# A change to a kernel

A Trainium2 kernel in Tile. Each change is traced through the code before it is run; then its result is given, and at the end why.

## The inputs

From the reference program:

~~~python
D_MODEL = 1024
BATCH = 1
SEQ = 512
DEPTH = 2
HEAD_DIM = 64
SC_WIDTH = 512
SC_TAPS = 3
DA_HEADS = 8
DA_WIDTH = DA_HEADS * HEAD_DIM
DA_PAIRS = ((128, 1), (512, 4), (2048, 16))
CC_WIDTH = 512
CC_TAPS = 31
SB_HEADS = 8
SB_WIDTH = SB_HEADS * HEAD_DIM
BLOCK_Q = 128
D_FF = 2816
FFN_TAPS = 3
REL_BUCKETS = 32
REL_MAX_DIST = 2048
EPS = 1e-6
N_EVEN = (DEPTH + 1) // 2
N_ODD = DEPTH // 2
EVEN_IN = 3 * SC_WIDTH + 3 * DA_WIDTH
EVEN_MIX = SC_WIDTH + DA_WIDTH
ODD_IN = 2 * CC_WIDTH + 3 * SB_WIDTH
ODD_MIX = CC_WIDTH + SB_WIDTH
kernel_name = "hybrid_shortconv_dilated_conformer_stickbreak"
_drawn_inputs = setup_inputs
def setup_inputs(seed: int = 0) -> dict:
    key = jax.random.key(seed)
    ks = jax.random.split(key, 20)
    nrm = lambda k, shape, scale: jax.random.normal(k, shape, jnp.float32) * scale
    return {
        "x": nrm(ks[0], (BATCH, SEQ, D_MODEL), 1.0),
        "norm_g": 1.0 + nrm(ks[1], (DEPTH, 4, D_MODEL), 0.05),
        "rel_bias": nrm(ks[2], (REL_BUCKETS, DA_HEADS), 0.5),
        "w_in_even": nrm(ks[3], (N_EVEN, D_MODEL, EVEN_IN), D_MODEL ** -0.5),
        "w_out_even": nrm(ks[4], (N_EVEN, EVEN_MIX, D_MODEL), EVEN_MIX ** -0.5),
        "w_sc": nrm(ks[5], (N_EVEN, SC_TAPS, SC_WIDTH), SC_TAPS ** -0.5),
        "w_in_odd": nrm(ks[6], (N_ODD, D_MODEL, ODD_IN), D_MODEL ** -0.5),
        "w_out_odd": nrm(ks[7], (N_ODD, ODD_MIX, D_MODEL), ODD_MIX ** -0.5),
        "w_cc": nrm(ks[8], (N_ODD, CC_TAPS, CC_WIDTH), CC_TAPS ** -0.5),
        "b_cc": nrm(ks[9], (N_ODD, CC_WIDTH), 0.02),
        "ln_cc_g": 1.0 + nrm(ks[10], (N_ODD, CC_WIDTH), 0.05),
        "ln_cc_b": nrm(ks[11], (N_ODD, CC_WIDTH), 0.02),
        "w_up": nrm(ks[12], (DEPTH, D_MODEL, 2 * D_FF), D_MODEL ** -0.5),
        "w_ffn_conv": nrm(ks[13], (DEPTH, FFN_TAPS, D_FF), FFN_TAPS ** -0.5),
        "b_ffn_conv": nrm(ks[14], (DEPTH, D_FF), 0.02),
        "w_down": nrm(ks[15], (DEPTH, D_FF, D_MODEL), D_FF ** -0.5),
    }
def setup_inputs(seed=0):
    import zlib
    import numpy as np
    out = dict(_drawn_inputs(seed))
    spreads = {}
    factors = {'b_cc': 3.66, 'ln_cc_b': 7.483, 'b_ffn_conv': 3.616}
    for name, (base, spread) in spreads.items():
        noise = np.random.default_rng([zlib.crc32(name.encode()), seed]).standard_normal(out[name].shape)
        drawn = base * np.exp(spread * noise) if base else spread * noise
        out[name] = __import__('jax').numpy.asarray(drawn.astype(out[name].dtype))
    for name, factor in factors.items():
        out[name] = (out[name] * factor).astype(out[name].dtype)
    return out
~~~

## The kernel

This version passes the check below.

~~~python
import math
from contextlib import ExitStack
import concourse.bass as bass
import concourse.tile as tile
from concourse import mybir
from concourse.masks import make_identity
from concourse._compat import with_exitstack
F32 = mybir.dt.float32
F32R = mybir.dt.float32r
BF16 = mybir.dt.bfloat16
AF = mybir.ActivationFunctionType
ALU = mybir.AluOpType
PSUM = bass.MemoryType.PSUM
DRAM = bass.MemoryType.DRAM
P = 128
S = 512
NT = S // P
D = 1024
KD = D // P
DFF = 2816
NF = DFF // P
ROUNDS = ((0, 8), (8, 7), (15, 7))
NH = 8
HD = 64
EPS = 1e-6
NEG = -1e30
TW = 640
NB_T4 = 25
NB_T2 = 7
NB_RBC = 2
NB_WR = 4
NB_WH = 6
NWARM = 10
NG = 2
NPART = 3
LN_AT = (("a", 7, 1), ("b", 7, 1), ("b", 7, 3), ("o", 15), ("o", 21))
C_AT = 1
Q_EVEN = (2, 1.5, 1.5, 1.5, 1.5, 1.5, 1.5, 1.4)
Q_ODD = (3.5, 3, 2, 1, 1, 1, 1, 1)
PRE_FILL = 6
POOL_CONV = (1, 3)
NB_CP = 2
O_PRE = ("g1", "a1", "q0", "k0")
O_LATE = ("g0", "a0")
O_FIRST = ("c1", "q0", "c0", "c3")
O_FILL = ("v", "q1", "c2", "q2", "q3")
PART_K = ((4, 5), (6,))
W_STEP = (0.0, 0.0)
POOL_W = (0.0, 0.5)
W_PRE = (1.0, 0.55)
W_UNIT = (2.0, 2.2)
MANUAL = {mybir.EngineType.PE}
VO_NG = 0
VO_SC = VO_NG + 64
VO_CC = VO_SC + 12
VO_BCC = VO_CC + 124
VO_LNG = VO_BCC + 4
VO_LNB = VO_LNG + 4
VO_FC = VO_LNB + 4
VO_FB = VO_FC + 132
VW = VO_FB + 44
def o_col(n):
    return {"a": 0, "g": 4, "q": 8, "k": 12}[n[0]] + int(n[1])
@with_exitstack
def trunk_kernel(ctx, tc, xT, vecs, relb, onehot, lnc, maskb,
                 w1e, wve, woe, w1o, wvo, woo, wup, wd0, wd1, wd2, outT):
    nc = tc.nc
    wdn = (wd0, wd1, wd2)
    cpool = ctx.enter_context(tc.tile_pool(name="cpool", bufs=1))
    wpool = ctx.enter_context(tc.tile_pool(name="wpool", bufs=1))
    big = ctx.enter_context(tc.tile_pool(name="big", bufs=1))
    tmp = ctx.enter_context(tc.tile_pool(name="tmp", bufs=1))
    sml = ctx.enter_context(tc.tile_pool(name="sml", bufs=4))
    psd = ctx.enter_context(tc.tile_pool(name="psd", bufs=1, space=PSUM))
    dram = ctx.enter_context(tc.tile_pool(name="dram", bufs=1, space=DRAM))
    cnt = [0]
    last_v = [None]
    last_a = [None]
    due_w = [0.0, 0.0]
    def nm(s):
        cnt[0] += 1
        return f"{s}{cnt[0]}"
    def T4(shape=(P, 2, S), dt=F32R, n="t4"):
        return big.tile(list(shape), dt, tag="t4", name=nm(n), bufs=NB_T4)
    def T2(n="t2", shape=(P, S), dt=F32):
        return tmp.tile(list(shape), dt, tag="t2", name=nm(n), bufs=NB_T2)
    def PB(n="ps"):
        return psd.tile([P, S], F32, tag="ps", name=nm(n), bufs=8)
    def SM(n, w=NT):
        return sml.tile([P, w], F32, tag=n, name=nm(n))
    def vc(i):
        return vec[:, i:i + 1]
    HV = ((0, 0, S // 2), (1, S // 2, S))
    warm = cpool.tile([P, S], BF16, name="warm")
    nc.gpsimd.memset(warm, 0.0)
    wps = PB("warm")
    for _ in range(NWARM):
        nc.tensor.matmul(wps, warm[:, 0:P], warm, start=True, stop=True)
    vec = cpool.tile([P, VW], F32, name="vec")
    nc.scalar.dma_start(vec, vecs)
    x_t = [cpool.tile([P, S], F32, name=f"x{k}") for k in range(KD)]
    def load_x(ks):
        for k in ks:
            nc.sync.dma_start(x_t[k], xT[k])
    ident = cpool.tile([P, P], F32, name="ident")
    make_identity(nc, ident)
    identb = cpool.tile([P, P], BF16, name="identb")
    nc.vector.tensor_copy(identb, ident)
    onesd = cpool.tile([P, 1], F32, name="onesd")
    nc.vector.memset(onesd, 1.0 / D)
    onesc = cpool.tile([P, 1], F32, name="onesc")
    nc.vector.memset(onesc, 1.0 / 512)
    mhalf = cpool.tile([P, NT], F32, name="mhalf")
    nc.vector.memset(mhalf, -0.5)
    rb_sb = cpool.tile([32, NH], F32, name="rb_sb")
    nc.gpsimd.dma_start(rb_sb, relb)
    oh_sb = T4((32, TW), F32, "oh")
    nc.gpsimd.dma_start(oh_sb, onehot)
    lc_sb = T4((1, TW), F32, "lc")
    nc.gpsimd.dma_start(lc_sb, lnc)
    one8 = cpool.tile([1, NH], F32, name="one8")
    nc.vector.memset(one8, 1.0)
    mk_sb = cpool.tile([P, P], BF16, name="mk_sb")
    mk_f = T2("mkf", (P, P))
    nc.gpsimd.dma_start(mk_f, maskb)
    nc.vector.tensor_copy(mk_sb, mk_f)
    def wsplit(raw, wh, wl, sl):
        last_a[0] = nc.scalar.copy(wh[:, sl], raw[:, sl]).ins
        due_w[0] += due_w[1]
        if due_w[0] >= 1:
            due_w[0] -= 1
            nc.gpsimd.tensor_tensor(wl[:, sl], raw[:, sl], wh[:, sl].bitcast(F32), op=ALU.subtract)
        else:
            last_v[0] = nc.vector.tensor_tensor(wl[:, sl], raw[:, sl], wh[:, sl].bitcast(F32),
                                                op=ALU.subtract).ins
    def walloc(n):
        raw = wpool.tile([P, n], F32, tag="wr", name=nm("wr"), bufs=NB_WR)
        wh = wpool.tile([P, n], F32R, tag="wh", name=nm("wh"), bufs=NB_WH)
        wl = wpool.tile([P, n], F32R, tag="wl", name=nm("wl"), bufs=NB_WH)
        return raw, wh, wl
    def wchunk(src, n):
        raw, wh, wl = walloc(n)
        nc.sync.dma_start(raw, src)
        wsplit(raw, wh, wl, slice(0, n))
        return wh, wl
    def kview(w):
        return w.rearrange("p (k c) -> p k c", c=P)
    def wtile(src, nk):
        wh, wl = wchunk(src, nk * P)
        return kview(wh), kview(wl)
    def mm3(ps, ah, al, bh, bl, first, last):
        nc.tensor.matmul(ps, ah, bh, start=first, stop=False)
        nc.tensor.matmul(ps, ah, bl, start=False, stop=False)
        nc.tensor.matmul(ps, al, bh, start=False, stop=last)
    def kstep(ps, w, k, r, first, last, c0=0, c1=S):
        mm3(ps[:, c0:c1], w[0][:, k], w[1][:, k], r[:, 0, c0:c1], r[:, 1, c0:c1], first, last)
    def mm_tile(ps, w, rhs, nk, c0=0, c1=S):
        for k in range(nk):
            kstep(ps, w, k, rhs[k], k == 0, k == nk - 1, c0, c1)
    def split(dst_h, dst_l, src):
        last_a[0] = nc.scalar.copy(dst_h, src).ins
        last_v[0] = nc.vector.tensor_tensor(dst_l, src, dst_h.bitcast(F32), op=ALU.subtract).ins
    def col_sum(accs, ones, t0=0, t1=NT):
        ps = PB("st")
        for t in range(t0, t1):
            for i, a in enumerate(accs):
                nc.tensor.matmul(ps[:, t:t + 1], a[:, t * P:(t + 1) * P], ones,
                                 start=(i == 0), stop=(i == len(accs) - 1))
        return ps
    def rsq(col, ps, t0=0, t1=NT):
        c0 = SM("c0")
        nc.vector.tensor_scalar(c0[:, t0:t1], ps[:, t0:t1], EPS, None, ALU.add)
        nc.gpsimd.tensor_tensor(col[:, t0:t1], c0[:, t0:t1], mhalf[:, t0:t1], ALU.pow)
    def bcast(col, t0=0, t1=NT):
        ps = PB("bc")
        for t in range(t0, t1):
            nc.tensor.matmul(ps[:, t * P:(t + 1) * P], col[:, t:t + 1].broadcast_to([P, P]), ident,
                             start=True, stop=True)
        return ps
    def ng(l, i, k):
        return vc(VO_NG + (l * 4 + i) * KD + k)
    def RBC():
        return tmp.tile([P, S], F32, tag="rbc", name=nm("rbc"), bufs=NB_RBC)
    class Norm:
        def __init__(self):
            self.us = [T4(n="u") for _ in range(KD)]
            self.col = SM("col")
            self.bc = RBC()
    def make_u(nr, l, i, k, c0, c1):
        g, u, x = ng(l, i, k), nr.us[k], x_t[k]
        nc.scalar.activation(u[:, 0, c0:c1], x[:, c0:c1], AF.Copy, scale=g)
        nc.vector.scalar_tensor_tensor(u[:, 1, c0:c1], x[:, c0:c1], g, u[:, 0, c0:c1].bitcast(F32),
                                       op0=ALU.mult, op1=ALU.subtract)
    def sqadd(acc, y, k, c0, c1):
        if k == 0:
            nc.scalar.activation(acc[:, c0:c1], y[:, c0:c1], AF.Square)
            return None
        sq = T2("sq")
        nc.scalar.activation(sq[:, c0:c1], y[:, c0:c1], AF.Square)
        nc.vector.tensor_tensor(acc[:, c0:c1], acc[:, c0:c1], sq[:, c0:c1], op=ALU.add)
    def first_stats(nr):
        acc = T2("acc")
        for k in range(KD):
            if k == 0:
                nc.gpsimd.tensor_tensor(acc, x_t[k], x_t[k], op=ALU.mult)
            else:
                sq = T2("sq")
                nc.gpsimd.tensor_tensor(sq, x_t[k], x_t[k], op=ALU.mult)
                nc.gpsimd.tensor_tensor(acc, acc, sq, op=ALU.add)
        r = Stage(nr.col, [acc], onesd, None, nr.bc)
        nr.late = (r.sums, r.cast)
    def first_group(srcs):
        nr = Norm()
        ws = [walloc(KD * P) for _ in srcs]
        hs = (slice(0, KD * P // 2), slice(KD * P // 2, KD * P))
        order = [("x", 0), ("w", 0), ("w", 1), ("x", 1), ("w", 2), ("w", 3), ("x", 2), ("x", 3)]
        for what, i in order:
            if what == "x":
                load_x([i])
                make_u(nr, 0, 0, i, 0, S)
            else:
                nc.sync.dma_start(ws[i][0][:, hs[0]], srcs[i][:, hs[0]])
                wsplit(*ws[i], hs[0])
        for i in range(4):
            nc.sync.dma_start(ws[i][0][:, hs[1]], srcs[i][:, hs[1]])
            load_x([4 + i])
            wsplit(*ws[i], hs[1])
            make_u(nr, 0, 0, 4 + i, 0, S)
        pss = [PB("sg") for _ in srcs]
        group(pss, [(kview(w[1]), kview(w[2])) for w in ws], nr, None)
        first_stats(nr)
        return nr, pss
    def half_x(l, i_post, ys, bc, hv, nr, nxt):
        _, c0, c1 = HV[hv]
        for k in range(KD):
            y, x = ys[k], x_t[k]
            nc.vector.scalar_tensor_tensor(y[:, c0:c1], y[:, c0:c1], ng(l, i_post, k), bc[:, c0:c1],
                                           op0=ALU.mult, op1=ALU.mult)
            nc.gpsimd.tensor_tensor(x[:, c0:c1], x[:, c0:c1], y[:, c0:c1], op=ALU.add)
            if nxt:
                make_u(nr, nxt[0], nxt[1], k, c0, c1)
            else:
                nc.sync.dma_start(outT[k][:, c0:c1], x[:, c0:c1])
    class Stage:
        def __init__(self, col, accs, ones, hv, bc=None):
            self.col, self.accs, self.ones, self.bc = col, accs, ones, bc
            self.t = (0, NT) if hv is None else (HV[hv][1] // P, HV[hv][2] // P)
        def sums(self):
            rsq(self.col, col_sum(self.accs, self.ones, *self.t), *self.t)
        def cast(self):
            pb = bcast(self.col, *self.t)
            if self.bc is not None:
                sl = slice(self.t[0] * P, self.t[1] * P)
                nc.scalar.copy(self.bc[:, sl], pb[:, sl])
            return pb
    def xsq(acc, hv):
        for k in range(KD):
            sqadd(acc, x_t[k], k, *HV[hv][1:])
    def transition(l, i_post, ys, post_half, nxt, srcs):
        ws = [wtile(s, KD) for s in srcs]
        col = SM("pcol")
        nr, acc = Norm(), T2("acc")
        pss = [PB("sg") for _ in srcs]
        box = {}
        a0 = post_half(0, None)
        s0 = Stage(col, a0, onesd, 0)
        a1 = post_half(1, s0.sums)
        s1 = Stage(col, a1, onesd, 1)
        bc0 = s0.cast()
        half_x(l, i_post, ys, bc0, 0, nr, nxt)
        r0, r1 = Stage(nr.col, [acc], onesd, 0, nr.bc), Stage(nr.col, [acc], onesd, 1, nr.bc)
        def second():
            half_x(l, i_post, ys, s1.cast(), 1, nr, nxt)
            xsq(acc, 0)
        group(pss, ws, nr, 0, {1: s1.sums, 4: second})
        group(pss, ws, nr, 1, {4: r0.sums, 7: r0.cast})
        xsq(acc, 1)
        nr.late = (r1.sums, r1.cast)
        return nr, pss
    def finish(l, i_post, ys, post_half):
        col = SM("pcol")
        s0 = Stage(col, post_half(0, None), onesd, 0)
        s1 = Stage(col, post_half(1, s0.sums), onesd, 1)
        half_x(l, i_post, ys, s0.cast(), 0, None, None)
        s1.sums()
        half_x(l, i_post, ys, s1.cast(), 1, None, None)
    def group(pss, ws, nr, hv, hooks={}):
        c0, c1 = (0, S) if hv is None else HV[hv][1:]
        for k in range(KD):
            if k in hooks:
                hooks[k]()
            for ps, w in zip(pss, ws):
                kstep(ps, w, k, nr.us[k], k == 0, k == KD - 1, c0, c1)
    def ytiles():
        ts = [T4((P, 2, S), F32, "y") for _ in range(KD // 2)]
        return [ts[k // 2][:, k % 2] for k in range(KD)]
    def last_proj(wsrc, rhs, nk, evac, ys):
        acc = T2("acc")
        for m in range(KD - NG):
            w = wtile(wsrc[m], nk)
            ps = PB("pp")
            mm_tile(ps, w, rhs, nk)
            evac(m, ps, 0, S)
            sqadd(acc, ys[m], m, 0, S)
        ws = [wtile(wsrc[m], nk) for m in range(KD - NG, KD)]
        pss = [PB("pp") for _ in range(NG)]
        def half(hv, hook):
            _, c0, c1 = HV[hv]
            for i in range(NG):
                mm_tile(pss[i], ws[i], rhs, nk, c0, c1)
                if i == 0 and hook:
                    hook()
                m = KD - NG + i
                evac(m, pss[i], c0, c1)
                if i < NG - 1:
                    sqadd(acc, ys[m], m, c0, c1)
                else:
                    sq = T2("sq")
                    nc.scalar.activation(sq[:, c0:c1], ys[m][:, c0:c1], AF.Square)
                    last = sq
            return [acc, last]
        return half
    def ffn_tile(l, j, pg, pu, bc):
        cw = [vc(VO_FC + (l * NF + j) * 3 + q) for q in range(3)]
        gs = T2("gs")
        nc.vector.tensor_tensor(gs, pg, bc, op=ALU.mult)
        c = T2("c")
        nc.scalar.activation(c, gs, AF.Identity, bias=vc(VO_FB + l * NF + j), scale=cw[2])
        nc.vector.scalar_tensor_tensor(c[:, 1:S], gs[:, 0:S - 1], cw[1], c[:, 1:S],
                                       op0=ALU.mult, op1=ALU.add)
        nc.vector.scalar_tensor_tensor(c[:, 2:S], gs[:, 0:S - 2], cw[0], c[:, 2:S],
                                       op0=ALU.mult, op1=ALU.add)
        nc.scalar.activation(c, c, AF.Silu)
        nc.gpsimd.tensor_tensor(c, c, bc, op=ALU.mult)
        f = T2("f")
        nc.vector.tensor_tensor(f, pu, c, op=ALU.mult)
        a = T4(n="act")
        split(a[:, 0], a[:, 1], f)
        return a
    def ffn(l, nr, pre, ys):
        def up(j, hooks=(None, None)):
            pg, pu = PB("pg"), PB("pu")
            mm_tile(pg, wtile(wup[l, j], KD), nr.us, KD)
            if hooks[0]:
                hooks[0]()
            mm_tile(pu, wtile(wup[l, NF + j], KD), nr.us, KD)
            if hooks[1]:
                hooks[1]()
            return pg, pu
        for r, (j0, nj) in enumerate(ROUNDS):
            acts = []
            for j in range(j0, j0 + nj):
                if j < 2:
                    if j == 0:
                        third = up(2, nr.late)
                    pg, pu = pre[2 * j], pre[2 * j + 1]
                elif j == 2:
                    pg, pu = third
                else:
                    pg, pu = up(j)
                acts.append(ffn_tile(l, j, pg, pu, nr.bc))
            if r < 2:
                for m in range(KD):
                    ps = PB("pp")
                    mm_tile(ps, wtile(wdn[r][l, m], nj), acts, nj)
                    if r == 0:
                        nc.scalar.copy(ys[m], ps)
                    else:
                        nc.vector.tensor_tensor(ys[m], ys[m], ps, op=ALU.add)
        def evac(m, ps, c0, c1):
            nc.vector.tensor_tensor(ys[m][:, c0:c1], ys[m][:, c0:c1], ps[:, c0:c1], op=ALU.add)
        return last_proj(wdn[2][l], acts, ROUNDS[2][1], evac, ys)
    def copy_evac(ys):
        def evac(m, ps, c0, c1):
            nc.scalar.copy(ys[m][:, c0:c1], ps[:, c0:c1])
        return evac
    def proj_steps(src, us, out):
        w = wtile(src, KD)
        ps = PB("pj")
        for k in range(KD):
            kstep(ps, w, k, us[k], k == 0, k == KD - 1)
            yield
        out(ps)
    def v_steps(src, us, col, vs):
        pss = [PB("pv") for _ in range(NT)]
        for q in range(4):
            wh, wl = wchunk(src[q], 1024)
            wh = wh.rearrange("p (k c) -> p k c", c=512)
            wl = wl.rearrange("p (k c) -> p k c", c=512)
            for kk in range(2):
                k = 2 * q + kk
                for t in range(NT):
                    sl = slice(t * P, (t + 1) * P)
                    mm3(pss[t], us[k][:, 0, sl], us[k][:, 1, sl], wh[:, kk], wl[:, kk],
                        k == 0, k == KD - 1)
                    yield
        for t in range(NT):
            v = T4((P, NH, 2, HD), F32R, "v")
            pv = pss[t].rearrange("p (h d) -> p h d", d=HD)
            nc.scalar.activation(v[:, :, 0], pv, AF.Copy, scale=col[:, t:t + 1])
            nc.vector.scalar_tensor_tensor(v[:, :, 1], pv, col[:, t:t + 1], v[:, :, 0].bitcast(F32),
                                           op0=ALU.mult, op1=ALU.subtract)
            vs.append(v.rearrange("p h a d -> p h (a d)"))
    def run_all(g):
        for _ in g:
            pass
    class Filler:
        def __init__(self, tick=None):
            self.q, self.cur, self.tick = [], None, tick
        def add(self, g):
            self.q.append(g)
        def take(self, n):
            while n > 0:
                if self.cur is None:
                    if not self.q:
                        return
                    self.cur = self.q.pop(0)
                try:
                    next(self.cur)
                    n -= 1
                    if self.tick:
                        self.tick()
                except StopIteration:
                    self.cur = None
        def drain(self):
            self.take(1 << 30)
    def qk_evac(ps, bc, scale, dst):
        o = T4(n="qk")
        if bc is None:
            split(o[:, 0], o[:, 1], ps)
        else:
            t = T2("qk")
            if scale is None:
                nc.vector.tensor_tensor(t, ps, bc, op=ALU.mult)
            else:
                nc.vector.scalar_tensor_tensor(t, ps, scale, bc, op0=ALU.mult, op1=ALU.mult)
            split(o[:, 0], o[:, 1], t)
        dst.append(o)
    def PT():
        a, b, c = T4(n="pt"), T4(n="pt"), T4((P, 2, 2, S // 2), n="pt")
        return (a, b), c
    def pt_split(pts, ps, i):
        isl = slice(i * P, (i + 1) * P)
        m = min(i + 1, 2)
        v = ps[:, 0:m * P].rearrange("p (j t) -> p j t", t=P)
        split(pts[0][0][:, 0:m, isl], pts[0][1][:, 0:m, isl], v)
        if i >= 2:
            m = i - 1
            v = ps[:, 2 * P:(i + 1) * P].rearrange("p (j t) -> p j t", t=P)
            csl = slice((i - 2) * P, (i - 1) * P)
            split(pts[1][:, 0, 0:m, csl], pts[1][:, 1, 0:m, csl], v)
    def pt_rhs(pts, j, a):
        if j < 2:
            return pts[0][a][:, j, j * P:S]
        return pts[1][:, a, j - 2, (j - 2) * P:S // 2]
    def attention(steps_a, vs, filler, quota, qks, mix, lag=2, hooks={}):
        pend = []
        state = {}
        def do_b():
            h, i, L = pend.pop(0)
            n = (i + 1) * P
            if i == 0:
                state[h] = PT()
            ps = PB("tp")
            for j in range(i + 1):
                nc.tensor.transpose(out=ps[:, j * P:(j + 1) * P], in_=L[:, j * P:(j + 1) * P], identity=ident)
            pt_split(state[h], ps, i)
        def do_c(h):
            pts = state.pop(h)
            pr, par = divmod(h, 2)
            po = PB("po")
            for j in range(NT):
                for a in range(2):
                    nc.tensor.matmul(po[:, j * P:S], vs[j][:, h], pt_rhs(pts, j, a),
                                     start=(j == 0 and a == 0), stop=(j == NT - 1 and a == 1))
            if par == 0:
                state["y", pr] = T2("yt")
            yt = state["y", pr]
            lo = T2("pvlo")
            nc.scalar.copy(lo[0:HD], po[HD:P])
            nc.vector.tensor_tensor(yt[par * HD:(par + 1) * HD], po[0:HD], lo[0:HD], op=ALU.add)
            if par == 1:
                y = T4(n="yb")
                split(y[:, 0], y[:, 1], yt)
                mix[4 + pr] = y
        seq = []
        units = [(h, i) for h in range(NH) for i in range(NT)]
        for n, (h, i) in enumerate(units):
            seq.append(("a", h, i))
            if n >= lag:
                ph, pi = units[n - lag]
                seq.append(("b", ph, pi))
                if pi == C_AT and ph > 0:
                    seq.append(("c", ph - 1, 0))
        for ph, pi in units[-lag:]:
            seq.append(("b", ph, pi))
        seq.append(("c", NH - 1, 0))
        for op, h, i in seq:
            if (op, h, i) in hooks:
                hooks[op, h, i]()
            if op == "a":
                if h % 2 == 0 and i == 0 and h > 0:
                    while len(qks[h // 2]) < 2:
                        filler.take(1)
                pend.append((h, i, steps_a(h, i, *qks[h // 2])))
            elif op == "b":
                do_b()
            else:
                if h == 0:
                    while len(vs) < NT:
                        filler.take(1)
                do_c(h)
            state["f"] = state.get("f", 0.0) + quota(h, op)
            n = int(state["f"])
            state["f"] -= n
            filler.take(n)
    def mixer_even(nr, pre):
        us, col, bc = nr.us, nr.col, nr.bc
        mix = [None] * KD
        vs = []
        qks = [[] for _ in range(NH // 2)]
        def qk(pr):
            yield from proj_steps(w1e[12 + pr], us, lambda ps: qk_evac(ps, bc, 0.125, qks[pr]))
            yield from proj_steps(w1e[16 + pr], us, lambda ps: qk_evac(ps, bc, None, qks[pr]))
        g = qk(1)
        for hook in nr.late:
            for _ in range(KD // 2):
                next(g)
            hook()
        run_all(g)
        fl = Filler()
        fl.add(v_steps(wve, us, col, vs))
        qk_evac(pre[0], bc, 0.125, qks[0])
        qk_evac(pre[1], bc, None, qks[0])
        zb = dram.tile([NH, P, TW], F32, name="zb")
        zr = dram.tile([NH, TW], F32, name="zr")
        fr = T4((NH, TW), F32, "fr")
        for c0, cn in ((0, 512), (512, TW - 512)):
            ps = PB("fb")
            nc.tensor.matmul(ps[0:NH, 0:cn], rb_sb, oh_sb[:, c0:c0 + cn], start=True, stop=False)
            nc.tensor.matmul(ps[0:NH, 0:cn], one8, lc_sb[:, c0:c0 + cn], start=False, stop=True)
            nc.scalar.copy(fr[:, c0:c0 + cn], ps[0:NH, 0:cn])
        nc.gpsimd.dma_start(zr, fr)
        zs = []
        def load_z(h):
            nc.gpsimd.dma_start(zb[h], zr[h:h + 1].broadcast_to([P, TW]))
            if h % 2 == 0:
                load_z.t = T4((P, 2, S), F32, "zt")
            src = zb[h].rearrange("p w -> (p w)")[P - 1:P - 1 + P * (TW - 1)]
            src = src.rearrange("(p w) -> p w", w=TW - 1)[:, 0:S]
            nc.gpsimd.dma_start(load_z.t[:, h % 2], src)
            zs.append(load_z.t[:, h % 2])
        for h in range(4):
            load_z(h)
        fl.drain()
        def sc(j, given=None):
            st = {}
            def put(name):
                def f(ps):
                    if name == "gb":
                        c = st["c"]
                        nc.gpsimd.tensor_tensor(c, c, bc, op=ALU.mult)
                        ff = T2("scf")
                        nc.vector.tensor_tensor(ff, ps, c, op=ALU.mult)
                        y = T4(n="ya")
                        split(y[:, 0], y[:, 1], ff)
                        mix[j] = y
                        return
                    t = T2(name)
                    nc.vector.tensor_tensor(t, ps, bc, op=ALU.mult)
                    st[name] = t
                    if name == "xa":
                        gc = st["gc"]
                        nc.gpsimd.tensor_tensor(t, t, gc, op=ALU.mult)
                        cw = [vc(VO_SC + j * 3 + q) for q in range(3)]
                        c = T2("scc")
                        nc.scalar.activation(c, t, AF.Copy, scale=cw[2])
                        nc.vector.scalar_tensor_tensor(c[:, 1:S], t[:, 0:S - 1], cw[1], c[:, 1:S],
                                                       op0=ALU.mult, op1=ALU.add)
                        nc.vector.scalar_tensor_tensor(c[:, 2:S], t[:, 0:S - 2], cw[0], c[:, 2:S],
                                                       op0=ALU.mult, op1=ALU.add)
                        st["c"] = c
                return f
            if given:
                put("gc")(given[0])
                put("xa")(given[1])
            else:
                yield from proj_steps(w1e[4 + j], us, put("gc"))
                yield from proj_steps(w1e[8 + j], us, put("xa"))
            yield from proj_steps(w1e[j], us, put("gb"))
        fl.add(sc(0, pre[2:4]))
        for g in (qk(2), sc(1), qk(3), sc(2), sc(3)):
            fl.add(g)
        def step_a(h, i, q, k):
            if i == 0:
                if h >= 2 and h + 2 < NH:
                    load_z(h + 2)
                step_a.mx, step_a.nmx, step_a.den, step_a.rden = SM("mx"), SM("nmx"), SM("den"), SM("rden")
            mx, nmx, den, rden = step_a.mx, step_a.nmx, step_a.den, step_a.rden
            rs = slice((h % 2) * HD, (h % 2 + 1) * HD)
            n = (i + 1) * P
            isl = slice(i * P, n)
            ps = PB("s")
            mm3(ps[:, 0:n], q[rs, 0, isl], q[rs, 1, isl], k[rs, 0, 0:n], k[rs, 1, 0:n], True, True)
            L = T2("L")
            nc.vector.tensor_tensor_reduce(
                out=L[:, 0:n], in0=ps[:, 0:n], in1=zs[h][:, S - n:S], scale=1.0, scalar=-3e38,
                op0=ALU.add, op1=ALU.max, accum_out=mx[:, i:i + 1])
            nc.vector.tensor_scalar(nmx[:, i:i + 1], mx[:, i:i + 1], -1.0, None, ALU.mult)
            nc.scalar.activation(L[:, 0:n], L[:, 0:n], AF.Exp, bias=nmx[:, i:i + 1],
                                 accum_out=den[:, i:i + 1])
            nc.vector.reciprocal(rden[:, i:i + 1], den[:, i:i + 1])
            nc.vector.tensor_scalar(L[:, 0:n], L[:, 0:n], rden[:, i:i + 1], None, ALU.mult)
            return L
        attention(step_a, vs, fl, lambda h, op: Q_EVEN[h], qks, mix)
        fl.drain()
        return mix
    def mixer_odd(nr, pre):
        us, col, bc = nr.us, nr.col, nr.bc
        mix = [None] * KD
        vs = []
        qks = [[] for _ in range(NH // 2)]
        banks = dict(zip(O_PRE, pre))
        def src(n):
            return w1o[o_col(n)]
        def proj(n):
            if n in banks:
                return
            w = wtile(src(n), KD)
            ps = PB("pj")
            for k in range(KD):
                kstep(ps, w, k, us[k], k == 0, k == KD - 1)
                yield
            banks[n] = ps
        for n, hook in zip(O_LATE, nr.late):
            run_all(proj(n))
            hook()
        ones = tmp.tile([P, S], F32, tag="rbc", name="ones", bufs=NB_RBC)
        nc.gpsimd.memset(ones, 1.0)
        scol, ncol = SM("scol"), SM("ncol")
        nc.vector.tensor_scalar(scol, col, 0.125, None, ALU.mult)
        nc.vector.tensor_scalar(ncol, col, -0.125, None, ALU.mult)
        gps = [T4((P, 2, S), F32, "gp") for _ in range(2)]
        ats = [T4((P, 2, S), F32, "ca") for _ in range(2)]
        gp = [gps[j // 2][:, j % 2] for j in range(4)]
        accs = [ats[j // 2][:, j % 2] for j in range(4)]
        def glu(j, pg, pa):
            sg = T2("sg")
            nc.vector.tensor_tensor(sg, pg, bc, op=ALU.mult)
            nc.scalar.activation(sg, sg, AF.Sigmoid)
            g, acc = gp[j], accs[j]
            nc.vector.tensor_tensor(g, pa, bc, op=ALU.mult)
            nc.gpsimd.tensor_tensor(g, g, sg, op=ALU.mult)
            def cw(q):
                return vc(VO_CC + j * 31 + q)
            if j in POOL_CONV:
                aops.extend(conv_act(acc, g, cw, j))
            else:
                ops.extend(conv(acc, g, cw, j))
        def conv(out, g, cw, j):
            box = []
            def tap0():
                box.append(PB("cv"))
                nc.vector.tensor_scalar(box[0], g, cw(30), vc(VO_BCC + j), ALU.mult, ALU.add)
            def tap(d):
                return lambda: nc.vector.scalar_tensor_tensor(
                    box[0][:, d:S], g[:, 0:S - d], cw(30 - d), box[0][:, d:S],
                    op0=ALU.mult, op1=ALU.add)
            return [tap0] + [tap(d) for d in range(1, 31)] + [lambda: nc.vector.tensor_copy(out, box[0])]
        def conv_act(acc, g, cw, j):
            def tap0():
                nc.scalar.activation(acc, g, AF.Identity, bias=vc(VO_BCC + j), scale=cw(30))
            def tap(d):
                def f():
                    pr = tmp.tile([P, S], F32, tag="cp", name=nm("cp"), bufs=NB_CP)
                    nc.scalar.activation(pr[:, 0:S - d], g[:, 0:S - d], AF.Copy, scale=cw(30 - d))
                    nc.gpsimd.tensor_tensor(acc[:, d:S], acc[:, d:S], pr[:, 0:S - d], op=ALU.add)
                return f
            return [tap0] + [tap(d) for d in range(1, 31)]
        ops, aops = [], []
        due = [0.0, 0.0]
        def weave(n):
            for i, (q, after) in enumerate(((ops, last_v), (aops, last_a))):
                due[i] += n[i]
                while due[i] >= 1 and q:
                    due[i] -= 1
                    with tc.issue_after(after[0]):
                        q.pop(0)()
        def ga(j):
            yield from proj(f"g{j}")
            yield from proj(f"a{j}")
            glu(j, banks[f"g{j}"], banks[f"a{j}"])
        def qk(pr):
            for n, b in ((f"q{pr}", None), (f"k{pr}", bc)):
                yield from proj(n)
                qk_evac(banks[n], b, None, qks[pr])
        def item(n):
            if n == "v":
                return v_steps(wvo, us, col, vs)
            return (ga if n[0] == "c" else qk)(int(n[1]))
        due_w[1] = POOL_W[0]
        for n in O_FIRST:
            for _ in item(n):
                weave(W_PRE)
        due_w[1] = POOL_W[1]
        fl = Filler(lambda: weave(W_STEP))
        for n in O_FILL:
            fl.add(item(n))
        def step_a(h, i, q, k):
            rs = slice((h % 2) * HD, (h % 2 + 1) * HD)
            n = (i + 1) * P
            isl = slice(i * P, n)
            ps = PB("z")
            mm3(ps[:, 0:n], q[rs, 0, isl], q[rs, 1, isl], k[rs, 0, 0:n], k[rs, 1, 0:n], True, False)
            nc.tensor.matmul(ps[:, isl], identb, mk_sb, start=False, stop=True)
            b, g = T2("b"), ps
            nc.scalar.activation(b[:, 0:n], ps[:, 0:n], AF.Sigmoid, scale=scol[:, i:i + 1])
            last_a[0] = nc.scalar.activation(g[:, 0:n], ps[:, 0:n], AF.Sigmoid, scale=ncol[:, i:i + 1]).ins
            r = g[:, 0:n][:, ::-1]
            nc.vector.tensor_tensor_scan(r, r, ones[:, 0:n], 1.0, ALU.mult, ALU.mult)
            last_v[0] = nc.vector.tensor_tensor(b[:, 0:n - 1], b[:, 0:n - 1], g[:, 1:n], op=ALU.mult).ins
            weave(W_UNIT)
            return b
        def quota(h, op):
            return Q_ODD[h]
        pss, wts = [], []
        def parts():
            wts.extend(wtile(woo[m], KD) for m in range(NPART))
            pss.extend(PB("pp") for m in range(NPART))
            for ks in PART_K:
                for m in range(NPART):
                    for k in ks:
                        while mix[k] is None:
                            yield
                        kstep(pss[m], wts[m], k, mix[k], k == 4, False)
                        yield
        fl.add(parts())
        def total(ts, n):
            t = T2(n)
            nc.vector.tensor_tensor(t, ts[0], ts[1], op=ALU.add)
            nc.vector.tensor_tensor(t, t, ts[2], op=ALU.add)
            nc.vector.tensor_tensor(t, t, ts[3], op=ALU.add)
            return t
        st = {}
        def ln0():
            weave((1000, 1000))
            st["a"] = total(accs, "asum")
        def ln1():
            ms = col_sum([st["a"]], onesc)
            st["m"] = SM("mcol")
            nc.vector.tensor_copy(st["m"], ms[:, 0:NT])
        def ln2():
            mbc = bcast(st["m"])
            sqs = []
            for j in range(4):
                nc.vector.tensor_tensor(accs[j], accs[j], mbc, op=ALU.subtract)
                sq = T2("lsq")
                nc.scalar.activation(sq, accs[j], AF.Square)
                sqs.append(sq)
            st["q"] = total(sqs, "qsum")
        def ln3():
            st["r"] = SM("rcol")
            rsq(st["r"], col_sum([st["q"]], onesc))
        def ln4():
            rbc = bcast(st["r"])
            for j in range(4):
                nc.vector.tensor_tensor(accs[j], accs[j], rbc, op=ALU.mult)
                f = T2("lnf")
                nc.scalar.activation(f, accs[j], AF.Silu, bias=vc(VO_LNB + j), scale=vc(VO_LNG + j))
                y = T4(n="yc")
                split(y[:, 0], y[:, 1], f)
                mix[j] = y
        fl.take(PRE_FILL)
        hooks = dict(zip(LN_AT, (ln0, ln1, ln2, ln3, ln4)))
        attention(step_a, vs, fl, quota, qks, mix, hooks=hooks)
        fl.drain()
        due_w[1] = 0.0
        return mix, pss, wts, hooks
    def out_odd(mix, pss, wts, hooks, ys):
        acc = T2("acc")
        seen = {m: {k for ks in PART_K for k in ks} for m in range(NPART)}
        count = [0]
        def step(m, k):
            if ("o", count[0]) in hooks:
                hooks["o", count[0]]()
            count[0] += 1
            if m == len(pss):
                wts.append(wtile(woo[m], KD))
                pss.append(PB("pp"))
            done = seen.setdefault(m, set())
            if k not in done:
                done.add(k)
                kstep(pss[m], wts[m], k, mix[k], len(done) == 1, len(done) == KD)
        n = KD - NG
        for m in range(n):
            for k in (4, 5, 6):
                step(m, k)
        for m in range(n):
            step(m, 7)
        for m in range(n):
            for k in range(4):
                step(m, k)
            nc.scalar.copy(ys[m], pss[m])
            sqadd(acc, ys[m], m, 0, S)
        ws = [wtile(woo[m], KD) for m in range(KD - NG, KD)]
        pl = [PB("pp") for _ in range(NG)]
        def half(hv, hook):
            _, c0, c1 = HV[hv]
            for i in range(NG):
                m = KD - NG + i
                mm_tile(pl[i], ws[i], mix, KD, c0, c1)
                if i == 0 and hook:
                    hook()
                nc.scalar.copy(ys[m][:, c0:c1], pl[i][:, c0:c1])
                if i < NG - 1:
                    sqadd(acc, ys[m], m, c0, c1)
                else:
                    last = T2("sq")
                    nc.scalar.activation(last[:, c0:c1], ys[m][:, c0:c1], AF.Square)
            return [acc, last]
        return half
    def ffn_srcs(l):
        return [wup[l, 0], wup[l, NF], wup[l, 1], wup[l, NF + 1]]
    ctx.enter_context(tc.manual_schedule(engines=MANUAL))
    with tc.manual_schedule(engines={mybir.EngineType.Activation, mybir.EngineType.DVE}):
        nr, pre = first_group([w1e[m] for m in (12, 16, 4, 8)])
    for l in range(2):
        if l == 0:
            mix = mixer_even(nr, pre)
            ys = ytiles()
            half = last_proj(woe, mix, KD, copy_evac(ys), ys)
        else:
            res = mixer_odd(nr, pre)
            ys = ytiles()
            half = out_odd(*res, ys)
        nr, pre = transition(l, 1, ys, half, (l, 2), ffn_srcs(l))
        ys = ytiles()
        half = ffn(l, nr, pre, ys)
        if l == 0:
            nr, pre = transition(l, 3, ys, half, (1, 0), [w1o[o_col(n)] for n in O_PRE])
        else:
            finish(l, 3, ys, half)
def _consts():
    import numpy as np
    w = np.arange(TW)
    d = 511 - w
    dd = np.maximum(d, 1).astype(np.float32)
    big = 16 + (np.log(dd / np.float32(16)) / np.float32(math.log(2048 / 16)) * np.float32(16)).astype(np.int32)
    b = np.where(d < 16, d, np.minimum(big, 31))
    onehot = np.zeros((32, TW), np.float32)
    lnc = np.full((1, TW), NEG, np.float32)
    for i in range(TW):
        if d[i] >= 0:
            onehot[b[i], i] = 1.0
            c = int(d[i] <= 128) + int(d[i] % 4 == 0) + int(d[i] % 16 == 0)
            if c:
                lnc[0, i] = math.log(c)
    r = np.arange(P)
    mask = np.where(r[:, None] <= r[None, :], NEG, 0.0).astype(np.float32)
    return onehot, lnc, mask
def _layout(inputs):
    import numpy as np
    def f(n):
        return np.asarray(inputs[n])
    def mblk(w, k=P):
        kk, m = w.shape[0] // P, w.shape[1] // P
        return w.reshape(kk, P, m, P).transpose(2, 1, 0, 3).reshape(m, P, kk * P)
    def vblk(w):
        return w.reshape(4, 2, P, 512).transpose(0, 2, 1, 3).reshape(4, P, 1024)
    def chan(v):
        return v.reshape(v.shape[0], -1, P).transpose(2, 1, 0)
    a = {}
    a["xT"] = f("x")[0].T.reshape(KD, P, S)
    parts = [f("norm_g").reshape(8 * KD, P).T]
    parts.append(chan(f("w_sc")[0]).reshape(P, -1))
    parts.append(chan(f("w_cc")[0]).reshape(P, -1))
    for n in ("b_cc", "ln_cc_g", "ln_cc_b"):
        parts.append(f(n).reshape(4, P).T)
    parts.append(np.concatenate([chan(f("w_ffn_conv")[l]).reshape(P, -1) for l in range(2)], 1))
    parts.append(f("b_ffn_conv").reshape(2 * NF, P).T)
    a["vecs"] = np.concatenate(parts, 1)
    a["relb"] = f("rel_bias")
    a["onehot"], a["lnc"], a["maskb"] = _consts()
    we = f("w_in_even")[0]
    a["w1e"] = mblk(we[:, :2560])
    a["wve"] = vblk(we[:, 2560:])
    a["woe"] = mblk(f("w_out_even")[0])
    wo = f("w_in_odd")[0]
    a["w1o"] = mblk(wo[:, :2048])
    a["wvo"] = vblk(wo[:, 2048:])
    a["woo"] = mblk(f("w_out_odd")[0])
    wu = f("w_up")
    a["wup"] = np.stack([mblk(wu[l]) for l in range(2)])
    wd = f("w_down")
    for r, (j0, nj) in enumerate(ROUNDS):
        a[f"wd{r}"] = np.stack([mblk(wd[l][j0 * P:(j0 + nj) * P]) for l in range(2)])
    return {n: np.ascontiguousarray(v) for n, v in a.items()}
_ORDER = ["xT", "vecs", "relb", "onehot", "lnc", "maskb", "w1e", "wve", "woe", "w1o", "wvo",
          "woo", "wup", "wd0", "wd1", "wd2"]
def kernel(**inputs):
    import numpy as _np
    import concourse.bacc as _bacc
    import concourse.tile as _tile
    from concourse import mybir as _mybir
    from concourse.bass_utils import run_bass_kernel_spmd as _run
    lay = _layout(inputs)
    nc = _bacc.Bacc("TRN2", target_bir_lowering=False, num_devices=1)
    arrays, args = {}, []
    for name in _ORDER:
        arr = lay[name]
        arrays[f"in_{name}_dram"] = arr
        args.append(nc.dram_tensor(f"in_{name}_dram", arr.shape, _mybir.dt.from_np(arr.dtype),
                                   kind="ExternalInput").ap())
    args.append(nc.dram_tensor("outT_dram", (KD, P, S), F32, kind="ExternalOutput").ap())
    with _tile.TileContext(nc) as tc:
        trunk_kernel(tc, *args)
    r = _run(nc, [arrays], core_ids=[0])
    got = r.results[0]["outT_dram"].reshape(D, S).T
    return _np.ascontiguousarray(got)[None]
~~~

## The check

Each version is built for the chip and then run in the instruction-level simulator with its race detector on. The run must end, and the outputs must be finite and agree with the reference within bounds. A version can fail by a data race, a semaphore race, a deadlock, NaN or inf, wrong values, a read of memory that it has not written, or a refusal by the build. The simulator fills memory that was never written with NaN and refuses most reads of bytes that still belong to an earlier tile. Tile gives a tile its slot at its first write; tiles of one tag take their slots in the order in which the code first writes them, while other ready work may be reordered; a deadlock over slots is found when the kernel is built.

## Change 1, to the kernel above

~~~diff
--- before.py
+++ after.py
@@ -46,6 +46,8 @@
 O_FILL = ("v", "q1", "c2", "q2", "q3")
 PART_K = ((4, 5), (6,))
 W_STEP = (0.0, 0.0)
+LOOK = 2
+O_MANUAL = {mybir.EngineType.Activation, mybir.EngineType.DVE, mybir.EngineType.Pool}
 POOL_W = (0.0, 0.5)
 W_PRE = (1.0, 0.55)
 W_UNIT = (2.0, 2.2)
@@ -381,12 +383,10 @@
             kstep(ps, w, k, us[k], k == 0, k == KD - 1)
             yield
         out(ps)
-    def v_steps(src, us, col, vs):
+    def v_steps(get, us, col, vs):
         pss = [PB("pv") for _ in range(NT)]
         for q in range(4):
-            wh, wl = wchunk(src[q], 1024)
-            wh = wh.rearrange("p (k c) -> p k c", c=512)
-            wl = wl.rearrange("p (k c) -> p k c", c=512)
+            wh, wl = (w.rearrange("p (a b) c -> p a (b c)", b=4) for w in get(q))
             for kk in range(2):
                 k = 2 * q + kk
                 for t in range(NT):
@@ -529,7 +529,7 @@
             hook()
         run_all(g)
         fl = Filler()
-        fl.add(v_steps(wve, us, col, vs))
+        fl.add(v_steps(lambda q: wtile(wve[q], KD), us, col, vs))
         qk_evac(pre[0], bc, 0.125, qks[0])
         qk_evac(pre[1], bc, None, qks[0])
         zb = dram.tile([NH, P, TW], F32, name="zb")
@@ -626,12 +626,24 @@
         def proj(n):
             if n in banks:
                 return
-            w = wtile(src(n), KD)
+            w = wget(n)
             ps = PB("pj")
             for k in range(KD):
                 kstep(ps, w, k, us[k], k == 0, k == KD - 1)
                 yield
             banks[n] = ps
+        names = list(O_LATE)
+        for n in O_FIRST + O_FILL:
+            names += {"v": ["v0", "v1", "v2", "v3"], "c": ["g" + n[1:], "a" + n[1:]],
+                      "q": [n, "k" + n[1:]]}[n[0]]
+        names = [n for i, n in enumerate(names) if n not in O_PRE and n not in names[:i]]
+        names += [f"o{m}" for m in range(KD)]
+        wready = {}
+        def wget(n):
+            while names and (n not in wready or len(wready) <= LOOK):
+                m = names.pop(0)
+                wready[m] = wtile({"v": wvo, "o": woo}[m[0]][int(m[1])] if m[0] in "vo" else src(m), KD)
+            return wready.pop(n)
         for n, hook in zip(O_LATE, nr.late):
             run_all(proj(n))
             hook()
@@ -684,8 +696,11 @@
                 due[i] += n[i]
                 while due[i] >= 1 and q:
                     due[i] -= 1
-                    with tc.issue_after(after[0]):
+                    if O_MANUAL:
                         q.pop(0)()
+                    else:
+                        with tc.issue_after(after[0]):
+                            q.pop(0)()
         def ga(j):
             yield from proj(f"g{j}")
             yield from proj(f"a{j}")
@@ -696,7 +711,7 @@
                 qk_evac(banks[n], b, None, qks[pr])
         def item(n):
             if n == "v":
-                return v_steps(wvo, us, col, vs)
+                return v_steps(lambda q: wget(f"v{q}"), us, col, vs)
             return (ga if n[0] == "c" else qk)(int(n[1]))
         due_w[1] = POOL_W[0]
         for n in O_FIRST:
@@ -725,7 +740,7 @@
             return Q_ODD[h]
         pss, wts = [], []
         def parts():
-            wts.extend(wtile(woo[m], KD) for m in range(NPART))
+            wts.extend(wget(f"o{m}") for m in range(NPART))
             pss.extend(PB("pp") for m in range(NPART))
             for ks in PART_K:
                 for m in range(NPART):
@@ -775,8 +790,8 @@
         attention(step_a, vs, fl, quota, qks, mix, hooks=hooks)
         fl.drain()
         due_w[1] = 0.0
-        return mix, pss, wts, hooks
-    def out_odd(mix, pss, wts, hooks, ys):
+        return mix, pss, wts, hooks, wget
+    def out_odd(mix, pss, wts, hooks, wget, ys):
         acc = T2("acc")
         seen = {m: {k for ks in PART_K for k in ks} for m in range(NPART)}
         count = [0]
@@ -785,7 +800,7 @@
                 hooks["o", count[0]]()
             count[0] += 1
             if m == len(pss):
-                wts.append(wtile(woo[m], KD))
+                wts.append(wget(f"o{m}"))
                 pss.append(PB("pp"))
             done = seen.setdefault(m, set())
             if k not in done:
@@ -802,7 +817,7 @@
                 step(m, k)
             nc.scalar.copy(ys[m], pss[m])
             sqadd(acc, ys[m], m, 0, S)
-        ws = [wtile(woo[m], KD) for m in range(KD - NG, KD)]
+        ws = [wget(f"o{m}") for m in range(KD - NG, KD)]
         pl = [PB("pp") for _ in range(NG)]
         def half(hv, hook):
             _, c0, c1 = HV[hv]
@@ -830,9 +845,10 @@
             ys = ytiles()
             half = last_proj(woe, mix, KD, copy_evac(ys), ys)
         else:
-            res = mixer_odd(nr, pre)
-            ys = ytiles()
-            half = out_odd(*res, ys)
+            with tc.manual_schedule(engines=O_MANUAL):
+                res = mixer_odd(nr, pre)
+                ys = ytiles()
+                half = out_odd(*res, ys)
         nr, pre = transition(l, 1, ys, half, (l, 2), ffn_srcs(l))
         ys = ytiles()
         half = ffn(l, nr, pre, ys)
~~~

### Trace

1. The diff, hunk by hunk.
 - Constants: `LOOK = 2`, and `O_MANUAL` with Activation, DVE and Pool.
 - `v_steps`: takes `get`, and regroups the [P, 8, 128] views as [P, 2, 512].
 - `mixer_even`: passes a `wtile` lambda for `wve`.
 - `mixer_odd`: `proj` takes its weights from `wget`. The new `names`, `wready` and `wget` touch tags `wr` (4 slots), `wh` and `wl` (6 each).
 - `weave`: drops `tc.issue_after` while `O_MANUAL` is non-empty.
 - `item("v")`, `parts`: use `wget`.
 - Return value and `out_odd` signature: carry `wget`; `step` and `ws` use it.
 - Driver: layer 1's mixer and `out_odd` run under `tc.manual_schedule(engines=O_MANUAL)`.

2. The `v_steps` view. Before, a [P, 1024] chunk was seen as k=2, c=512, so element (kk, c) sat at kk·512 + c. Now `kview` gives k=8, c=128, then `"p (a b) c -> p a (b c)"` with b=4 gives a=2 and width 512. Element (a, b, c) sits at (4a+b)·128 + c = 512a + (128b + c). These are the same addresses, and the merged dims are contiguous. `wtile(wve[q], KD)` loads KD·P = 1024 columns, the same size as before. The generator unpacks into two names. This closes.

3. Contents of `names`. It starts as g0, a0. O_FIRST adds g1, a1, q0, k0, g0, a0, g3, a3. O_FILL adds v0..v3, q1, k1, g2, a2, q2, k2, q3, k3. The filter removes the O_PRE names g1, a1, q0, k0 and the second g0, a0; inside the comprehension `names` is still the old list, so `names[:i]` is the intended prefix. Then o0..o7 follow. Final order: g0 a0 g3 a3 v0 v1 v2 v3 q1 k1 g2 a2 q2 k2 q3 k3 o0..o7.

4. Does the order of requests equal the order of `names`? O_LATE asks for g0, a0. c1, q0 and c0 find every bank present in `banks` and return early. c3 asks for g3, a3. The filler is one queue run one generator at a time: v, q1, c2, q2, q3, then `parts`. So the orders agree, and no name is requested twice or missed. The weights reach the right consumer: `src(m)` for g, a, q, k, `wvo[int]` for v and `woo[int]` for o.

5. First trips of `wget`. For g0: `wready` is empty, g0 is loaded (len 1), a0 (2), g3 (3); `len(wready) <= LOOK` is false; g0 is popped, leaving {a0, g3}. For a0: len is 2, a3 is loaded, a0 is popped, leaving {g3, a3}. In general each request writes the weight two places ahead and leaves two waiting. In the sequential part the tile two ahead takes the slot of the tile six places before it, four before the current one. That tile's matmuls are already emitted, so its release does not depend on anything later. Slots suffice here.

6. Middle trips, `parts`. At k3 `wready` is {k3, o0}, o1 is loaded and k3 leaves, so {o0, o1}. `wget("o0")` writes o2, `wget("o1")` writes o3, `wget("o2")` writes o4. o4 takes the slot of q3 (o3, o2, o1, o0, k3, q3 are the six before it), and q3's matmuls are done in code order. Afterwards o0, o1, o2 are held in `wts`, and {o3, o4} wait in `wready`. Five of the six slots are live once k3 is released.

7. The last trips, in `out_odd`. The first loop runs `for m in range(n): for k in (4, 5, 6): step(m, k)` with n = 6. For m = 0, 1, 2 the `seen` sets hold 4, 5, 6 and nothing is emitted; the count runs 0..8. At count 9, m = 3 equals `len(pss)`, so `wget("o3")` runs: len({o3, o4}) = 2, o5 is loaded into k3's slot and o3 is popped. Live in `wh`: o0..o5, all six.
 At count 12, m = 4: `wget("o4")` sees {o4, o5}, len 2 <= 2, and `names` is [o6, o7]. It loads o6. That is a seventh live tile of tag `wh`, and of `wl`.

8. Can o6 get a slot? Its `wh` is first written by `wsplit`: `last_a[0] = nc.scalar.copy(wh[:, sl], raw[:, sl]).ins`. Tiles of one tag take slots in code order, o0..o5 hold all six, and the last loop finishes with o0 first, so here it needs o0's slot. o0's readers still to come are `step(0, 7)` at count 18 and `step(0, k)` for k in 0..3, from count 24. Those last four read `mix[0]`..`mix[3]`.

9. Who writes `mix[0..3]`? `ln4`, hooked at ("o", 21). Its `nc.scalar.activation(f, accs[j], AF.Silu, ...)` and the `nc.scalar.copy` in `split` are Activation instructions traced at count 21, after the o6 copy traced at count 12. The driver puts this whole region under `tc.manual_schedule(engines=O_MANUAL)`, which includes Activation, so code order is kept on that engine. The Trainium skill's PSUM page also states that ScalarE's queue is strict FIFO, so nothing at run time could pass the blocked copy.
 The cycle: the copy into o6's `wh` waits for o0's release; that waits for `kstep(pss[0], wts[0], 0..3)`; these wait for `ln4`'s copies; those stand behind the o6 copy on Activation.

10. Could the cycle be escaped? Could o0 be released early? No: `wts[0]` is read by `kstep` until `len(done) == KD`, reached only in the last loop. Could `ln4` have run earlier? `LN_AT` holds `("o", 21)` as its last entry, and `step` fires it only when `count[0]` is 21. Could the `raw` slot matter instead? `wr` needs only its own copy and subtraction, and is not the limit. In the earlier code o6 was allocated at `ws = [wtile(...)]`, after the last k loop of m = 0..5 and hence after `ln4`; exactly six tiles were live, matching NB_WH = 6. The lookahead alone makes it seven.
 The vector subtraction of o6 writes `wl` in the same position. DVE is also manual and also carries `ln4`'s work, which is a second cycle of the same kind. At m = 5, `wget("o5")` asks for o7, with the same fault again.

11. Remaining places. Without `issue_after`, the conv taps follow code order on DVE, Activation and Pool; their data dependencies are still tracked, so this gives no race. `names` is empty when `ws` asks for o6 and o7, but both would be in `wready`, so there is no KeyError. `res` has five members and `out_odd(*res, ys)` matches its six parameters. No traced operand changes dtype or memory, so no build refusal on those grounds shows before scheduling.

12. Weighing. The view and naming changes are sound. The slot cycle at count 12 is fixed by code order and does not depend on timing: o6 needs o0's `wh` slot, and o0's last readers need Activation work queued behind o6's first write. The forecast is a deadlock over slots, found when the kernel is built.

Verdict before the run: it deadlocks (chance of passing: 3 in 100).

### Result

The version deadlocked.

~~~text
DeadlockException: Deadlock detected!
Tile wh1190_6815 (needed by I-6818, InstTensorCopy from kernel.py::130) is waiting for a slot of tag 'wh' of pool 'wpool' (bufs=6); all of that tag's slots are held by wh1037_6146, wh1063_6262, wh1091_6396, wh1094_6402, wh1097_6408, wh1186_6799.
Tile wr1222_7011 (needed by I-7014, InstDMACopy from kernel.py::145) is waiting for a slot of tag 'wr' of pool 'wpool' (bufs=4); all of that tag's slots are held by wr1189_6814, wr1196_6839, wr1216_6999, wr1219_7005.
If the tiles on a line above must be live at the same time, raise bufs= for their tag or give some of them another tag.
  line 931, in kernel: with _tile.TileContext(nc) as tc:
~~~

## Trying a fix

Steps 7 to 9 found this fault. `wh1190_6815`, whose first write is I-6818, is o6; the six holders `wh1037_6146` to `wh1186_6799` are o0 to o5. The `wr1222_7011` line follows from it: o6, o7 and two `transition` chunks hold those four slots. The last NG weights need loading on request only.

~~~diff
--- before.py
+++ after.py
@@ -641,5 +641,5 @@
         wready = {}
         def wget(n):
-            while names and (n not in wready or len(wready) <= LOOK):
+            while names and (n not in wready or (len(wready) <= LOOK and len(names) > NG)):
                 m = names.pop(0)
                 wready[m] = wtile({"v": wvo, "o": woo}[m[0]][int(m[1])] if m[0] in "vo" else src(m), KD)
~~~

With o6 and o7 left in `names`, the requests for o4 and o5 load nothing, so `wh` and `wl` stay at six live tiles. `ws` then loads o6 and o7 after `ln4` and the last reads of o0 and o1. The banks peak at six plus two. Earlier code was not listed as waiting for slots; the remaining risk is a fault in the manually ordered tail that the deadlock hid, or a race seen only when the program runs. Chance of passing: 88 in 100.

The patched version passed the check.

The pass confirms that the patch cures the fault for the check: with o6 and o7 held back, the `wh` cycle is gone, and the manually ordered tail brought no second fault; the patched version was not run on a chip. It gives up the lookahead for those two weights and keeps the rest. Raising `NB_WH` to 8 was not tested. The rest of the change was not tested alone.

## Why change 1 failed

Tiles of one tag take their slots in code order, and the message and `NB_WH` give six for `wh`. A lookahead may not write a seventh while the tile whose slot it needs is held for readers that depend on later work of the same manually ordered engine. Before the change, `ws = [wtile(woo[m], KD) for m in range(KD - NG, KD)]` stood after the whole last loop, with `ln4` already traced.

On a chip. The build stops while the instructions are being ordered, so no program exists and nothing reaches a chip.

The trace in hindsight. The forecast of the trace was right, and steps 7 to 9 decided it. The result confirms the `wh` cycle, with the Activation copy as the waiting instruction. The second cycle of step 10, through `wl` and DVE, is not named by the message and was not run apart. The patched version has neither, since o6 and o7 are now loaded when `ws` asks for them, after the last `kstep` on each of o0 to o5. The pass also fits step 2 on the `v_steps` view and step 11 on the dropped `issue_after`.

To carry over. When a change loads weights ahead under a fixed number of slots, count the tiles live at each request, including those held for later reads. Where that count exceeds `bufs`, check whether the work that frees the first of the held tiles to be released is traced behind the new tile's first write on an engine kept in code order.
